# A change to a kernel

A Trainium2 kernel in raw Bass. Each change is traced through the code before it is run; then its result is given, and at the end why.

## The inputs

From the reference program:

~~~python
D_MODEL = 1024
BATCH = 1
SEQ = 512
DEPTH = 2
HEAD_DIM = 64
D_MIX = D_MODEL
N_META = 16
BLOCK = 128
PAD = BLOCK - N_META
ROPE_THETA = 500000.0
ROPE_DIM = HEAD_DIM // 4
NEG = -1e30
DSA_HEADS = 4
IDX_HEADS = 4
IDX_DIM = 64
TOPK_MAX = 256
FOX_HEADS = 4
GLA_HEADS = 4
GLA_DK = 64
GLA_DV = 128
GLA_RANK = 16
GLA_TAU = 16.0
GLA_CHUNK = 64
D_FF = ((8 * D_MODEL + 3 * 256 - 1) // (3 * 256)) * 256
IN_SPLITS = (
    DSA_HEADS * HEAD_DIM, HEAD_DIM, HEAD_DIM,
    IDX_HEADS * IDX_DIM, IDX_HEADS, IDX_DIM,
    FOX_HEADS * HEAD_DIM, FOX_HEADS * HEAD_DIM, FOX_HEADS * HEAD_DIM, FOX_HEADS,
    GLA_HEADS * GLA_DK, GLA_HEADS * GLA_DK, GLA_HEADS * GLA_DV, GLA_HEADS * GLA_DV, GLA_RANK,
)
N_IN = sum(IN_SPLITS)
kernel_name = 'hybrid_dsa_fox_gla_block'
_drawn_inputs = setup_inputs
def setup_inputs(seed: int = 0) -> dict:
    key = jax.random.key(seed)
    ks = jax.random.split(key, 16)
    f32 = jnp.float32
    def normal(k, shape, scale):
        return jax.random.normal(k, shape, f32) * scale
    def gain(k, shape):
        return 1.0 + 0.02 * jax.random.normal(k, shape, f32)
    return {
        'x': normal(ks[0], (BATCH, SEQ, D_MODEL), 1.0),
        'meta_tokens': normal(ks[1], (N_META, D_MODEL), 1.0),
        'attn_norm': gain(ks[2], (DEPTH, D_MODEL)),
        'w_in': normal(ks[3], (DEPTH, D_MODEL, N_IN), D_MODEL ** -0.5),
        'dsa_q_norm': gain(ks[4], (DEPTH, HEAD_DIM)),
        'dsa_k_norm': gain(ks[5], (DEPTH, HEAD_DIM)),
        'fox_q_norm': gain(ks[6], (DEPTH, HEAD_DIM)),
        'fox_k_norm': gain(ks[7], (DEPTH, HEAD_DIM)),
        'fox_f_bias': 2.0 + normal(ks[8], (DEPTH, FOX_HEADS), 0.1),
        'gla_gate_w2': normal(ks[9], (DEPTH, GLA_RANK, GLA_HEADS * GLA_DK), GLA_RANK ** -0.5),
        'gla_gate_b': normal(ks[10], (DEPTH, GLA_HEADS * GLA_DK), 0.1),
        'gla_out_norm': gain(ks[11], (DEPTH, GLA_DV)),
        'w_out': normal(ks[12], (DEPTH, D_MIX, D_MODEL), D_MIX ** -0.5),
        'ffn_norm': gain(ks[13], (DEPTH, D_MODEL)),
        'w_gate_up': normal(ks[14], (DEPTH, D_MODEL, 2 * D_FF), D_MODEL ** -0.5),
        'w_down': normal(ks[15], (DEPTH, D_FF, D_MODEL), D_FF ** -0.5),
    }
def setup_inputs(seed=0):
    import zlib
    import numpy as np
    out = dict(_drawn_inputs(seed))
    spreads = {}
    factors = {'dsa_q_norm': 8.0,
     'dsa_k_norm': 8.0,
     'fox_q_norm': 8.0,
     'fox_k_norm': 8.0,
     'gla_out_norm': 4.125}
    for name, (base, spread) in spreads.items():
        noise = np.random.default_rng([zlib.crc32(name.encode()), seed]).standard_normal(out[name].shape)
        drawn = base * np.exp(spread * noise) if base else spread * noise
        out[name] = jnp.asarray(drawn.astype(out[name].dtype))
    for name, factor in factors.items():
        out[name] = (out[name] * factor).astype(out[name].dtype)
    return out
~~~

## The kernel

This version passes the check below. Parts that the changes do not touch are left out, as marked.

~~~python
from contextlib import ExitStack
import numpy as np
import concourse.bass as bass
from concourse import mybir
F32 = mybir.dt.float32
F32R = mybir.dt.float32r
BF16 = mybir.dt.bfloat16
I32 = mybir.dt.int32
ALU = mybir.AluOpType
ACT = mybir.ActivationFunctionType
AX = mybir.AxisListType
DEPTH, D, SEQ, META = 2, 1024, 512, 16
NB = 5
BLK = -(-(META + SEQ) // NB)
N = -(-NB * BLK // 4) * 4
HALF = N // 2
NT = META + SEQ
CUT = NT // 2
QB = 128
NQ = 1 + SEQ // QB
KT = D // 128
FF = 2816
MF = FF // 128
# ... lines 24 to 28 left out
DKIK, IQ, SMALL, DQ, FQ, FK, FV, GQ, GK, GV, GG = 0, 1, 3, 4, 6, 8, 10, 12, 14, 16, 20
N_PROJ, N_OUT, N_GU, N_DN = 24, KT, 2, 3 * KT
UNITS = N_PROJ + N_OUT + N_GU + N_DN
U_OUT, U_GU, U_DN = N_PROJ, N_PROJ + N_OUT, N_PROJ + N_OUT + N_GU
STREAM = DEPTH * UNITS
DN_PARTS = (8, 8, 6)
GROUPS_7 = MF - 1
PAIRS = KT // 2
BLOCK = PAIRS * 128
RAW_B21, RAW_B11, RAW_B22, RAW_B12 = range(4)
SUM_P, SUM_V, SUM_R, SUM_T = range(4)
FORM_F1, FORM_F4, FORM_F5, FORM_F3 = range(4)
PRODUCTS = ("a22_b22", "f1_v", "a21_b12", "f5_r", "f3_b11", "a11_t", "f4_p")
# ... lines 42 to 45 left out
P_ATT, P_FFN, P_DQ, P_DK, P_FQ, P_FK, P_GO, P_GB, P_FB, P_W2 = 0, 8, 16, 17, 18, 19, 20, 21, 23, 24
# ... lines 47 to 84 left out
NORM_ORDER = [DKIK, DQ, DQ + 1, FQ, FQ + 1, FK, FK + 1] + [GV + h for h in range(4)]
# ... lines 86 to 138 left out
AUX_KINDS = ("prenorm", "norm", "rope", "turn_tile", "gate", "index", "logits", "turn", "meta_turn", "turn_k", "gla_att", "gla_out",
             "gla_kv", "back")
WIDE_KINDS = ("prenorm", "norm", "rope", "turn_tile", "gate", "turn_k", "gla_att", "gla_out")
# ... lines 142 to 149 left out
        before = {}
# ... lines 151 to 200 left out
def has_part(engine, step):
    if step[0] != "proj":
        return engine in ON[step[0]]
    _, k, hf, p = step
# ... lines 205 to 210 left out
ORDER, AUX, AUX_BEGUN = [], [], []
# ... lines 212 to 218 left out
SQUARES = {k: n for n, k in enumerate(NORM_ORDER)}
# ... lines 220 to 226 left out
TOKENS = [slice(0, NT)] * (DEPTH - 1) + [slice(META, META + SEQ)]
# ... lines 228 to 233 left out
        self.sq_ready = sem(f"sq_ready_of{l}")
        self.sq_whole = sem(f"sq_whole_of{l}")
        self.sq_split = sem(f"sq_split_of{l}")
        self.summed = sem(f"summed_of{l}")
# ... lines 238 to 275 left out
        self.sum_hi = sem(f"sum_hi_of{l}")
        self.sum_split = sem(f"sum_split_of{l}")
        self.acc_free = sem(f"acc_free_of{l}")
# ... lines 279 to 286 left out
        self.pv_summed = sem("pv_summed")
        self.rt_summed = sem("rt_summed")
        self.group_hi = sem("group_hi")
        self.group_lo = sem("group_lo")
        self.product_done = sem("product_done")
# ... lines 292 to 298 left out
        self.group_loaded = [sem(f"group_loaded{b}") for b in range(2)]
def loads_before(l, n):
    return l * ((GROUPS_7 + n % 2) // 2) + (n + 1) // 2
def hybrid_block(nc, hT, weights, groups, params, consts, out):
    with ExitStack() as ctx:
# ... lines 304 to 335 left out
        sqb = sb("sqb", [128, 2, N])
        with ExitStack() as split_sums:
            sum_parts = sb("sum_parts", [128, 2, N], F32R, split_sums)
        rnb = sb("rnb", [128, 2, N])
        rstd = sb("rstd", [128, NT])
# ... lines 341 to 411 left out
        half_done = sem("half_done")
# ... lines 413 to 418 left out
        sv = GroupSems(sem)
# ... lines 420 to 429 left out
        def wide(l, b):
            return two_banks(b, CUT) if len(PARTS[l]) == 2 else bank(b, SEQ)
        def tokens(l, ap):
            return halves(ap) if len(PARTS[l]) == 2 else ap[:, TOKENS[l]]
# ... lines 434 to 462 left out
        def group_slot(n):
            if n % 2:
                return raw4[:, 0], hi_a, sums_a, sums_lo_a, lo_raw_a
            return raw4[:, 1], hi_b, sums_b, sums_lo_b, lo_raw_b
# ... lines 467 to 474 left out
        def _(sp):
            def load_unit(n, b):
                sp.wait_ge(split_done, n + 1)
                sp.dma_start(raw[:, b].rearrange("p k n -> p (k n)"), weights[n]).then_inc(raw_loaded[b], 16)
# ... lines 479 to 481 left out
            load_unit(0, 0)
# ... lines 483 to 485 left out
            load_unit(1, 1)
            sp.dma_start(cst[:, C_BLK:], consts[:, C_BLK:]).then_inc(cst_loaded, 16)
            sp.dma_start(par_all[:, 0, P_FFN:], params[0, :, P_FFN:]).then_inc(par_rest, 16)
            for l in range(1, DEPTH):
                sp.dma_start(par_all[:, l], params[l]).then_inc(par_rest, 16)
            for b in range(2):
                load_unit(2 + b, b)
            for l in range(DEPTH):
                ev, g0 = layer[l], l * GROUPS_7
                def proj(k, hf, p):
                    load_unit(l * UNITS + k + 4, k % 2)
# ... lines 497 to 507 left out
                        row = at + 16 * hh
                        sp.dma_start(xnb[row:row + 16, 0], feat[ROPE_ROWS[hh], place(k)]).then_inc(ev.packed[n], 16)
                def spread(n):
                    sp.wait_ge(ev.roped, n + 1)
                    for k in ROPED[n]:
                        for hh in range(2):
                            row = group_rows(k)[1] + 16 * hh
                            sp.dma_start(feat[ROPE_ROWS[hh], place(k)], xnb[row:row + 16, 0]).then_inc(ev.spread[n], 16)
# ... lines 516 to 524 stand in the diff
                        sp.wait_ge(sv.forms_ready, (l + 1) * PAIRS)
                    else:
# ... lines 527 to 532 stand in the diff
                    if l < DEPTH - 1 and n == U_DN + 3:
                        sp.wait_ge(sv.hidden, (l + 1) * MF)
                        sp.dma_start(cst[:, C_COS:C_CAU], consts[:, C_COS:C_CAU]).then_inc(cst_loaded, 16)
            for k in range(KT):
                sp.wait_ge(layer[-1].acc_free, ACC_FFN + k + 1)
                if k < KT - 1:
                    sp.dma_start(out[k * 128:(k + 1) * 128, :], h[:, k, META:META + SEQ]).then_inc(stored, 16)
            rows, half = slice((KT - 1) * 128, KT * 128), SEQ // 2
            sp.dma_start(out[rows, 0:half], h[:, KT - 1, META:META + half]).then_inc(stored, 16)
            sp.wait_ge(layer[-1].acc_free, ACC_FFN + KT + 1)
# ... lines 543 to 545 left out
        def _(pool):
            pool.sem_inc(split_done, 2)
            def split_unit(n, b):
                pool.wait_ge(hi_done, n + 1)
                nc.gpsimd.tensor_tensor(wlo[:, b], raw[:, b], whi[:, b].bitcast(F32),
                                        ALU.subtract).then_inc(split_done, 1)
            for l in range(DEPTH):
                ev, g0 = layer[l], l * GROUPS_7
                split, zeroed = [2 + l * UNITS], [0]
                def proj(k, hf, p):
                    split_unit(l * UNITS + k + 2, k % 2)
# ... lines 557 to 564 left out
                def masks():
                    if l:
                        pool.wait_ge(half_done, 4 + 2 * l * UNITS)
# ... lines 568 to 616 left out
                def square(k):
                    pool.wait_ge(ev.sq_whole, SPLIT_SQUARES.index(k) + 1)
                    pool.wait_ge(ev.sq_ready, SQUARES[k] + 1)
                    nc.gpsimd.tensor_tensor(sq_parts[:, 0], sqb[:, 0], sq_parts[:, 1].bitcast(F32), ALU.subtract).then_inc(ev.sq_split, 1)
                do = dict(proj=proj, square_parts=square, masks=masks, clear_fox=clear_fox, spread_sums=spread_sums, clear_even=clear_even,
                          clear_gla_even=clear_gla_even, clear_gla_odd=clear_gla_odd)
                for b in range(2):
                    if l == 0:
# ... lines 625 to 633 stand in the diff
                        pool.wait_ge(half_done, l * (2 * UNITS) + 4 + 2 * (U_GU + 2))
                    elif n > 2:
                        pool.wait_ge(sv.product_done, len(PRODUCTS) * (g0 + n - 2))
# ... lines 637 to 642 stand in the diff
        def _(pe):
            pe.sem_inc(half_done, 4)
            for l in range(DEPTH):
                ev, par, g0 = layer[l], par_all[:, l], l * GROUPS_7
                ident, ones = cols(C_ID, 128), cols(C_ONE, 128)
                def job_begin(job):
                    p, _, before = AUX[l][job]
                    for q, n in before:
# ... lines 651 to 665 left out
                def unit_part(b, n, bank_no, hf, parts, x, order=range(KT), first=True, last=True, waits={}):
                    if hf == 0:
                        pe.wait_ge(hi_done, l * UNITS + (n + 1))
# ... lines 669 to 672 left out
                    if hf == 0:
                        pe.wait_ge(split_done, l * UNITS + (n + 3))
                    low_pass(n, b, bank_no, parts[hf], x, order, last).then_inc(half_done, 2 // len(parts))
# ... lines 676 to 679 left out
                def prenorm(which):
                    b0, done = job_begin(("prenorm", which))
                    if which == 0:
                        pe.wait_ge(h_done, l * KT + KT)
                    else:
                        pe.wait_ge(ev.sum_split, 1)
                        for hf, cut in enumerate(PARTS[l]):
                            for part in range(2):
                                ins = nc.tensor.matmul(bank(b0 + hf, cut.stop - cut.start), ones_r[:, 0:128],
                                                       sum_parts[:, part, cut], start=(part == 0), stop=(part == 1))
                        ins.then_inc(done, 1)
                        return
                    for hf, cut in enumerate(PARTS[0]):
                        ins = nc.tensor.matmul(bank(b0 + hf, cut.stop - cut.start), ones_r[:, 0:128].bitcast(F32), rnb[:, 0, cut],
                                               start=True, stop=True)
                    ins.then_inc(done, 1)
                def first_halves():
                    halves_now = proj_halves(l)[:3 if l else 2]
                    x_first = l * (2 * KT)
                    pe.wait_ge(hi_done, l * UNITS + 1)
# ... lines 700 to 714 left out
                    else:
                        for ks in (range(KT - 1), (KT - 1,)):
                            for n, hf in halves_now:
                                pe.wait_ge(layer[l - 1].acc_free, ACC_FFN + KT - 1 + PROJ_AT[l][(n, hf)] // 2)
                                pe.wait_ge(hi_done, l * UNITS + n + 1)
# ... lines 720 to 723 left out
                    for n, hf in halves_now:
                        pe.wait_ge(split_done, l * UNITS + (n + 3))
                        low_pass(n, n, PROJ_AT[l][(n, hf)], proj_cut(l, n, hf), x_tiles, range(KT), True).then_inc(half_done, 2 if proj_first(l, n) else 1)
                    return [("proj", n, hf, p) for n, hf in halves_now for p in range(PIECES)] + [("prenorm", 0)]
                def proj(k, hf, p):
# ... lines 729 to 731 left out
                    if p == 0:
                        if begins:
                            pe.wait_ge(hi_done, l * UNITS + (k + 1))
# ... lines 735 to 744 left out
                    if begins:
                        pe.wait_ge(split_done, l * UNITS + (k + 3))
                    for n in range(KT):
                        ins = nc.tensor.matmul(o, wlo[:, k % 2, n], xhi[:, n, cut], start=False, stop=(n == KT - 1))
                    ins.then_inc(half_done, 2 if proj_first(l, k) else 1)
# ... lines 750 to 775 left out
                def turn_tile(k):
# ... lines 777 to 781 left out
                    for i in range(NQ):
                        col = b0 * 512 + i * 128
                        of = tokens_of(i) if i else slice(0, QB)
# ... lines 785 to 921 left out
                def out(part):
                    if part < 2:
                        if part == 0:
                            pe.wait_ge(ev.feat_ready, 2 * N_PROJ)
                            pe.wait_ge(ev.gla_split, 4)
                        pe.wait_ge(hi_done, l * UNITS + (U_OUT + part + 1))
                        pe.wait_ge(split_done, l * UNITS + (U_OUT + part + 3))
# ... lines 929 to 944 left out
                    for n in range(2):
                        for hf in range(len(parts)):
                            ks = mixer_tiles[1] if (n, hf) in early else range(KT)
                            high_pass(n, n, 2 * n + hf, parts[hf], mix_tiles, ks, (n, hf) not in early)
                            low_pass(n, n, 2 * n + hf, parts[hf], mix_tiles, ks, True).then_inc(half_done, 2 // len(parts))
                do = dict(prenorm=prenorm, proj=proj, norm=norm, rope=rope, turn_tile=turn_tile, turn_k=turn_k, gate=gate,
# ... lines 951 to 957 left out
                with pe.Fori(1, N_OUT // 2) as j:
                    for b in range(2):
                        pe.wait_ge(ev.acc_free, j * 2 + (b + 1))
                        for hf in range(len(parts)):
                            unit_part(b, j * 2 + (U_OUT + b), 2 * b + hf, hf, parts, mix_tiles)
                for ks in (range(KT - 1), (KT - 1,)):
                    for n in range(2):
                        pe.wait_ge(ev.acc_free, N_OUT + n + 1)
                        pe.wait_ge(hi_done, l * UNITS + (U_GU + n + 1))
                        for hf in range(len(parts)):
# ... lines 968 to 978 stand in the diff
                width = HALF_WIDTH[l]
                pe.wait_ge(sv.forms_ready, (l + 1) * PAIRS)
                def even_x(cut):
                    return lambda i: (xhi[:, 2 * i, cut], xlo[:, 2 * i, cut])
                def odd_tiles(cut):
                    return lambda i: (xhi[:, 2 * i + 1, cut], xlo[:, 2 * i + 1, cut])
                def form(f):
                    return lambda i: (fhi[:, i, f, 0:width], flo[:, i, f, 0:width])
                def product(bank_no, high, low, x, begins):
                    for i in range(PAIRS):
                        of = slice(i * 128, (i + 1) * 128)
                        for t in range(2):
                            nc.tensor.matmul(bank(bank_no, width), high[:, of], x(i)[t], start=(begins and i == 0 and t == 0),
                                             stop=False, skip_group_check=True)
                    return [(low[:, i * 128:(i + 1) * 128], x(i)[0]) for i in range(PAIRS)]
                def low_products(bank_no, pairs):
                    for n, (low, x) in enumerate(pairs):
                        ins = nc.tensor.matmul(bank(bank_no, width), low, x, start=False, stop=(n == PAIRS - 1), skip_group_check=True)
                    return ins
                for n in range(1, GROUPS_7 + 1):
                    _, hi, _, sums_lo, lo_raw = group_slot(n)
                    at, seen = group_banks(n), 3 * (g0 + n - 1)
                    if n == 2:
                        pe.wait_ge(ev.acc_free, ACC_FFN)
                    elif n > 2:
                        pe.wait_ge(sv.gate_scaled, l * MF + n - 1)
                    pe.wait_ge(sv.group_hi, seen + 1)
                    rest = product(at["x"], hi[:, 1], lo_raw[:, 1], odd_tiles(t2), True)
                    pe.wait_ge(sv.group_lo, seen + 1)
                    low_products(at["x"], rest).then_inc(sv.product_done, 1)
                    pe.wait_ge(sv.group_hi, seen + 2)
                    rest = product(at["z"], hi[:, 3 + SUM_V], sums_lo[:, SUM_V], form(FORM_F1), True)
                    pe.wait_ge(sv.group_lo, seen + 2)
                    low_products(at["z"], rest).then_inc(sv.product_done, 1)
                    pe.wait_ge(sv.snapped, 2 * (g0 + n) - 1)
                    rest = product(at["x"], hi[:, 2], lo_raw[:, 2], even_x(t2), False)
                    low_products(at["x"], rest).then_inc(sv.product_done, 1)
                    pe.wait_ge(sv.group_hi, seen + 3)
                    rest = product(at["y"], hi[:, 3 + SUM_R], sums_lo[:, SUM_R], form(FORM_F5), True)
                    pe.wait_ge(sv.group_lo, seen + 3)
                    low_products(at["y"], rest).then_inc(sv.product_done, 1)
                    pe.wait_ge(sv.snapped, 2 * (g0 + n))
                    rest = product(at["z"], hi[:, 0], lo_raw[:, 0], form(FORM_F3), False)
                    low_products(at["z"], rest).then_inc(sv.product_done, 1)
                    rest = product(at["v"], hi[:, 3 + SUM_T], sums_lo[:, SUM_T], even_x(t1), True)
                    low_products(at["v"], rest).then_inc(sv.product_done, 1)
                    pe.wait_ge(sv.u_ready, g0 + n)
                    rest = product(at["y"], hi[:, 3 + SUM_P], sums_lo[:, SUM_P], form(FORM_F4), False)
                    low_products(at["y"], rest).then_inc(sv.product_done, 1)
                def hidden_tiles(k):
                    return hhi[:, k], hlo[:, k]
                pe.wait_ge(sv.gate_scaled, l * MF + GROUPS_7)
# ... lines 1031 to 1037 left out
                with pe.Fori(1, KT // 2) as j:
                    for b in range(2):
                        pe.wait_ge(ev.acc_free, j * 2 + (ACC_FFN + b - 1))
# ... lines 1041 to 1046 left out
        def _(act):
# ... lines 1048 to 1052 left out
            def x_high(k, gain, of=slice(0, NT)):
                nc.scalar.activation(xhi[:, k, of], h[:, k, of], ACT.Copy, scale=gain).then_inc(xhi_ready, 1)
            def square_of(k, slot, of=slice(0, NT)):
                return nc.scalar.activation(sqb[:, slot, of], h[:, k, of], ACT.Square)
            def round_slot(b):
                return nc.scalar.activation(whi[:, b], raw[:, b], ACT.Copy).then_inc(hi_done, 1)
# ... lines 1059 to 1070 left out
            for l in range(DEPTH):
                ev, par, g0 = layer[l], par_all[:, l], l * GROUPS_7
                half0 = l * (2 * UNITS) + 4
                raw0 = l * (8 * UNITS)
                own = [0]
                def round_unit(n, slot):
                    act.wait_ge(half_done, n * 2 + (half0 - 2))
                    act.wait_ge(raw_loaded[slot], (n - slot) * 8 + (raw0 + 16))
                    round_slot(slot)
                def chain(ins):
                    own[0] += 1
                    ins.then_inc(ev.act_step, 1)
                    act.wait_ge(ev.act_step, own[0])
# ... lines 1084 to 1092 left out
                def prenorm(which):
                    act.wait_ge(cst_loaded, 16)
                    m = l if which else 0
                    rsqrt_mean(("prenorm", which), D, rstd[:], m)
                    nc.scalar.activation(rstd[:, TOKENS[m]], rstd[:, TOKENS[m]], ACT.Exp, scale=-0.5).then_inc(ev.rstd_ready, 1)
# ... lines 1098 to 1142 left out
                def turn_tile(k):
                    b0, taken, _ = wait_done(("turn_tile", k))
# ... lines 1145 to 1158 left out
                def turn_k(t):
                    b0, taken, _ = wait_done(("turn_k", t))
                    nc.scalar.activation(k_gla[:, :, t * 128:(t + 1) * 128], turned(b0), ACT.Copy).then_inc(taken, 1)
                def gate_split():
# ... lines 1163 to 1166 left out
                    for row in (ROW_LR, 0):
                        nc.scalar.activation(lr_parts[row:row + RANK], feat[ROW_LR:ROW_LR + RANK, place(SMALL)],
                                             ACT.Copy).then_inc(ev.gate_hi, 1)
                def gate(t):
                    b0, taken, _ = wait_done(("gate", t))
                    nc.scalar.activation(halves(feat[:, place(GG + 2 + t)]), two_banks(b0), ACT.Identity,
                                         bias=par[:, P_GB + t:P_GB + t + 1]).then_inc(taken, 1)
# ... lines 1174 to 1188 left out
                def part(k):
                    act.wait_ge(ev.normed, NORMS[k] + 1)
                    if k < FK:
                        nc.scalar.activation(q_odd[64:128, k - FQ], feat[64:128, place(k)], ACT.Copy).then_inc(ev.parted, 1)
                        return
                    for hd in (2 * (k - FK), 2 * (k - FK) + 1):
                        r = head_rows(hd)
                        nc.scalar.activation(k_fox[r, hd], feat[r, place(k)], ACT.Copy).then_inc(ev.parted, 1)
                def even_q():
                    act.wait_ge(ev.decayed, 1)
                    act.wait_ge(ev.parted, 6)
                    nc.scalar.activation(feat[0:64, pair(FK)], feat[0:64, pair(GQ)], ACT.Copy).then_inc(ev.even_q_ready, 1)
# ... lines 1201 to 1210 left out
                def index(i, hd):
                    b0, taken, _ = wait_done(("index", i, hd))
# ... lines 1213 to 1233 left out
                def turn(g, i, hd):
                    b0, taken, _ = wait_done(("turn", g, i, hd))
# ... lines 1236 to 1238 left out
                    nc.scalar.activation(probs_t[:, t % 2, 0:i].rearrange("p j q -> p (j q)"), bank(b0, i * QB), ACT.Copy).then_inc(taken, 1)
                def meta_turn(g, i):
                    b0, taken, _ = wait_done(("meta_turn", g, i))
# ... lines 1242 to 1244 left out
                    nc.scalar.activation(p_meta_t[:, n % 2, rows], bank(b0, rows.stop), ACT.Copy).then_inc(taken, 1)
                def gla_out(c):
                    b0, taken, _ = wait_done(("gla_out", c))
                    for a in range(2):
                        ins = nc.scalar.activation(feat[:, place(GV + a):place(GV + a) + 3:2, block_of(c)], bank(b0 + a, 2 * BLK)
                                                   .rearrange("p (h t) -> p h t", h=2), ACT.Copy)
# ... lines 1251 to 1262 left out
                def mixed(g, i):
                    b0, _, _ = wait_done(("back", g, i))
# ... lines 1265 to 1268 left out
                    nc.scalar.activation(mix_hi[:, 2 * g:2 * g + 2, tokens_of(i)],
                                         bank(b0, 2 * QB).rearrange("p (t q) -> p t q", t=2)[:, :, rows_of(i)], ACT.Copy).then_inc(ev.mixed_hi, 1)
                def gla_mix(hd):
                    act.wait_ge(ev.gla_mixed, hd + 1)
                    nc.scalar.activation(mix_hi[:, 4 + hd], feat[:, place(GG + hd)], ACT.Copy).then_inc(ev.gla_hi, 1)
                do = dict(prenorm=prenorm, proj=proj, square=square, square_parts=square, norm=norm, split_k=split_k, split_q=split_q_hi, part=part, even_q=even_q,
                          turn_tile=turn_tile,
                          turn_k=turn_k, gate_split=gate_split, gate=gate, gate_log=gate_log, gate_exp=gate_exp, fox_log=fox_log,
                          index=index, logits=logits, turn=turn, meta_turn=meta_turn, mixed=mixed,
                          gla_out=gla_out, silu=silu, gla_mix=gla_mix)
                for step in ORDER[l][ACTE]:
                    do[step[0]](*step[1:])
                of = TOKENS[l]
                width = HALF_WIDTH[l]
# ... lines 1283 to 1288 stand in the diff
                    x_high(m, par[:, P_FFN + m:P_FFN + m + 1], of)
                    if m >= 2:
                        act.wait_ge(ev.summed, m - 1)
                    else:
                        wait_done(("norm", GV + 3))
                    square_of(m, m % 2, of).then_inc(ev.sq_ready, 1)
                    if m % 2:
                        if m > 1:
                            act.wait_ge(sv.forms_summed, l * PAIRS + m // 2)
                        nc.scalar.activation(odd_x[:, of], h[:, m, of], ACT.Copy,
# ... lines 1299 to 1323 stand in the diff
                def silu_gate(n):
                    act.wait_ge(sv.gate_scaled, l * MF + n + 1)
                    nc.scalar.activation(sg[:, of], sg[:, of], ACT.Silu).then_inc(sv.sg_ready, 1)
# ... lines 1327 to 1334 stand in the diff
                    if n > 1:
                        act.wait_ge(sv.gate_scaled, l * MF + n)
                    snapshot(n, "a22_b22", "x", s0[:, 0:width])
                    silu_gate(n - 1)
                    if n > 2:
                        act.wait_ge(sv.hidden, l * MF + n - 1)
                    snapshot(n, "f1_v", "z", s1[:, n % 2, 0:width])
                    if n < GROUPS_7:
                        sums_high(n + 1)
                act.wait_ge(sv.group_lo, 3 * (g0 + GROUPS_7 - 1) + 1)
                for k in range(EARLY_HID):
                    hidden_high(k)
                for n in (U_DN, U_DN + 1):
                    round_unit(n, n % 2)
                silu_gate(GROUPS_7)
                nc.scalar.preload_act_table_set("natural_log_exp_and_others")
                act.wait_ge(sv.product_done, len(PRODUCTS) * (g0 + GROUPS_7))
                for k in range(EARLY_HID, 2 * EARLY_HID):
                    hidden_high(k)
                round_unit(U_DN + 2, 0)
# ... lines 1355 to 1357 left out
                for m in range(KT):
                    for v in ahead.get(m, (3 * m + 2, 3 * m + 3, 3 * m + 4)):
                        if l < DEPTH - 1 or U_DN + v < UNITS:
                            round_unit(U_DN + v, v % 2)
                    act.wait_ge(ev.acc_free, ACC_FFN + m + 1)
                    if l < DEPTH - 1:
                        x_high(m, par[:, P_NEXT + m:P_NEXT + m + 1])
                        act.wait_ge(h_done, l * KT + (KT + m - 1))
                        square_of(m, m % 2).then_inc(ev.sq_ready, 1)
                    if m == 1:
                        round_unit(U_DN + 7, 1)
        @block.vector
        def _(dve):
            def x_low(k, gain, n, of=slice(0, NT)):
                dve.wait_ge(xhi_ready, n + 1)
                nc.vector.scalar_tensor_tensor(xlo[:, k, of], h[:, k, of], gain, xhi[:, k, of].bitcast(F32), ALU.mult,
                                               ALU.subtract).then_inc(x_ready, 1)
# ... lines 1375 to 1383 left out
            for l in range(DEPTH):
                ev, par, g0 = layer[l], par_all[:, l], l * GROUPS_7
                half0 = l * (2 * UNITS) + 4
                own = [0]
                def chain(ins):
                    own[0] += 1
                    ins.then_inc(ev.dve_step, 1)
                    dve.wait_ge(ev.dve_step, own[0])
                dve.sem_inc(ev.acc_free, 2)
# ... lines 1393 to 1399 left out
                def proj(k, hf, p):
# ... lines 1401 to 1404 left out
                    dve.wait_ge(half_done, half0 + (2 * k + hf + 1))
# ... lines 1406 to 1421 left out
                def rope(n):
# ... lines 1423 to 1429 left out
                    nc.vector.tensor_tensor(x, x, other, ALU.add).then_inc(ev.roped, 1)
                def split_k(m):
                    dve.wait_ge(ev.key_hi, 4 - 2 * m)
                    r = head_rows(m)
                    for hh in (m, 1 - m):
                        nc.vector.tensor_tensor(kk[head_rows(hh), 2 * m + 1, 0:NT], feat[r, place(DKIK), 0:NT],
                                                kk[r, 2 * m, 0:NT].bitcast(F32), ALU.subtract).then_inc(ev.key_split, 1)
                def split_q_lo(n):
# ... lines 1438 to 1440 left out
                    nc.vector.tensor_tensor(split_q(n)[head_rows(1 - hh)], feat[r, place(k), 0:NT], split_q(n)[r].bitcast(F32),
                                            ALU.subtract).then_inc(ev.query_split, 1)
# ... lines 1443 to 1446 left out
                def gate_sum(t):
                    for c in range(NB):
                        of = feat[:, place(GG + 2 + t), block_of(c)]
# ... lines 1450 to 1523 left out
                def select(i):
                    nk = keys_to(i)
                    sc = score[:, i % 2, 0:nk]
                    if nk - TOPK <= 16:
# ... lines 1528 to 1537 left out
                        nc.vector.scalar_tensor_tensor(sc, sc, NEG, causal_to(nk), ALU.mult, ALU.add).then_inc(ev.selected, 1)
                    else:
                        chain(nc.vector.tensor_scalar(score[:, i % 2, 0:nk], score[:, i % 2, 0:nk], TAKEN / 2, NEG, ALU.is_gt, ALU.mult))
                        nc.vector.tensor_tensor(score[:, i % 2, tokens_of(i)], score[:, i % 2, tokens_of(i)],
                                                causal16[:, NT - QB:], ALU.add).then_inc(ev.selected, 1)
                    dve.wait_ge(ev.selected, i)
                def logits(g, i, hd):
# ... lines 1545 to 1559 left out
                    nc.vector.tensor_tensor_reduce(probs[rows, u % 3, 0:nk], ps[rows, at:at + nk], hide, -1.0, -TAKEN,
                                                   ALU.add, ALU.min, stat[rows, 0, w:w + 1]).then_inc(taken, 1)
# ... lines 1562 to 1572 left out
                def mixed(g, i):
                    dve.wait_ge(ev.mixed_hi, GROUPS[l][(g, i)] + 1)
                    b0, taken, _ = wait_done(("back", g, i))
                    tiles = slice(2 * g, 2 * g + 2)
                    nc.vector.tensor_tensor(mix_lo[:, tiles, tokens_of(i)],
                                            bank(b0, 2 * QB).rearrange("p (t q) -> p t q", t=2)[:, :, rows_of(i)],
                                            mix_hi[:, tiles, tokens_of(i)].bitcast(F32), ALU.subtract).then_inc(taken, 1)
                def gla_att(c):
                    b0, taken, _ = wait_done(("gla_att", c))
# ... lines 1582 to 1615 left out
                def gla_lo(hd):
                    dve.wait_ge(ev.gla_mixed, hd + 1)
                    dve.wait_ge(ev.gla_hi, hd + 1)
                    nc.vector.tensor_tensor(mix_lo[:, 4 + hd], feat[:, place(GG + hd)], mix_hi[:, 4 + hd].bitcast(F32),
                                            ALU.subtract).then_inc(ev.gla_split, 1)
# ... lines 1621 to 1626 left out
                of = TOKENS[l]
                t1, t2 = TOKEN_HALVES[l]
                width = HALF_WIDTH[l]
                def forms(i):
                    gain = par[:, P_FFN + 2 * i:P_FFN + 2 * i + 1]
                    f = form_sum[:, :, 0:width]
                    dve.wait_ge(sv.odd_scaled, l * PAIRS + i + 1)
                    if i:
                        dve.wait_ge(sv.forms_hi, l * PAIRS + i)
                    chain(nc.vector.scalar_tensor_tensor(f[:, FORM_F1], h[:, 2 * i, t1], gain, odd_x[:, t1], ALU.mult, ALU.subtract))
                    nc.vector.tensor_tensor(f[:, FORM_F4], odd_x[:, t1], odd_x[:, t2], ALU.add)
                    chain(nc.vector.tensor_tensor(f[:, FORM_F5], f[:, FORM_F1], odd_x[:, t2], ALU.subtract))
                    nc.vector.scalar_tensor_tensor(f[:, FORM_F3], h[:, 2 * i, t2], gain, f[:, FORM_F5], ALU.mult,
                                                   ALU.add).then_inc(sv.forms_summed, 1)
                def forms_low(i):
                    f = form_sum[:, :, 0:width]
# ... lines 1643 to 1666 stand in the diff
                    nc.vector.tensor_tensor(sums[:, SUM_R], sums[:, SUM_P], raw_blocks[:, RAW_B22], ALU.add).then_inc(sv.rt_summed, 1)
                    dve.wait_ge(sv.rt_summed, 2 * (g0 + n) - 1)
                    nc.vector.tensor_tensor(sums[:, SUM_T], sums[:, SUM_R], raw_blocks[:, RAW_B12], ALU.add).then_inc(sv.rt_summed, 1)
                def raw_low(n):
                    raw_blocks, hi, _, _, lo_raw = group_slot(n)
                    dve.wait_ge(sv.group_hi, 3 * (g0 + n) - 2)
                    nc.vector.tensor_tensor(lo_raw[:], raw_blocks[:, RAW_B11:RAW_B12 + 1], hi[:, 0:3].bitcast(F32),
                                            ALU.subtract).then_inc(sv.group_lo, 1)
                def sums_low(n, a, hi_count):
                    _, hi, sums, sums_lo, _ = group_slot(n)
# ... lines 1677 to 1682 stand in the diff
                    nc.vector.tensor_tensor(u_part[:, 0:width], bank(group_banks(n)["y"], width), s0[:, 0:width], ALU.add).then_inc(sv.u_ready, 1)
                def up_second(n):
                    dve.wait_ge(sv.product_done, len(PRODUCTS) * (g0 + n - 1) + DONE["f3_b11"])
                    dve.wait_ge(sv.u_ready, g0 + n)
                    nc.vector.tensor_tensor(up[:, t2], bank(group_banks(n)["z"], width), u_part[:, 0:width], ALU.subtract)
                def gates(n):
                    at = group_banks(n)
                    dve.wait_ge(sv.product_done, len(PRODUCTS) * (g0 + n - 1) + DONE["f4_p"])
                    chain(nc.vector.tensor_tensor(w_part[:, 0:width], bank(at["y"], width), s0[:, 0:width], ALU.add))
                    chain(nc.vector.tensor_tensor(bank(at["v"], width), bank(at["v"], width), w_part[:, 0:width], ALU.subtract))
                    nc.vector.tensor_tensor(halves(sg[:, of]), two_banks(at["v"], width), halves(rstd[:, of]), ALU.mult).then_inc(sv.gate_scaled, 1)
                def up_first(n):
                    dve.wait_ge(sv.snapped, 2 * (g0 + n))
                    chain(nc.vector.tensor_tensor(up[:, t1], w_part[:, 0:width], s1[:, n % 2, 0:width], ALU.subtract))
                def hidden(n):
                    dve.wait_ge(sv.sg_ready, l * MF + n + 1)
                    nc.vector.tensor_tensor(hid[:, n, of], up[:, of], sg[:, of], ALU.mult).then_inc(sv.hidden, 1)
# ... lines 1700 to 1709 stand in the diff
                        dve.wait_ge(half_done, half0 + 2 * (U_GU + 1))
                        nc.vector.tensor_tensor(tokens(l, sg[:]), wide(l, 0), tokens(l, rstd[:]), ALU.mult).then_inc(sv.gate_scaled, 1)
                        dve.wait_ge(half_done, half0 + 2 * (U_GU + 2))
                        dve.wait_ge(sv.sg_ready, l * MF + 1)
                        nc.vector.tensor_tensor(tokens(l, hid[:, 0]), wide(l, 2), tokens(l, sg[:]), ALU.mult).then_inc(sv.hidden, 1)
                        dve.wait_ge(sv.hidden, l * MF + 1)
                        dve.sem_inc(ev.acc_free, 1)
                    else:
                        gates(n - 1)
                    if n < GROUPS_7:
                        rt_sums(n + 1)
# ... lines 1721 to 1723 left out
                    if n < GROUPS_7:
                        raw_low(n + 1)
# ... lines 1726 to 1729 left out
                    if n < GROUPS_7:
                        sums_low(n + 1, SUM_P, 3 * n + 2)
                    up_second(n)
                    if n < GROUPS_7:
                        sums_low(n + 1, SUM_R, 3 * n + 3)
                gates(GROUPS_7)
                up_first(GROUPS_7)
                hidden(GROUPS_7)
# ... lines 1738 to 1741 left out
                for m in range(KT):
                    dve.wait_ge(half_done, half0 + 2 * (U_DN + (m + 5 if m < 2 else 3 * (m + 1))))
                    scaled = (sg, up)[m % 2]
                    if l == DEPTH - 1 and m == KT - 1:
                        for a in (0, SEQ // 2):
                            of = slice(META + a, META + a + SEQ // 2)
                            chain(nc.vector.tensor_tensor(scaled[:, of], wide(l, 2 * (m % 2))[:, a:a + SEQ // 2], rstd[:, of], ALU.mult))
                            nc.vector.tensor_tensor(h[:, m, of], scaled[:, of], h[:, m, of], ALU.add).then_inc(ev.acc_free, 1)
                        continue
                    chain(nc.vector.tensor_tensor(tokens(l, scaled[:]), wide(l, 2 * (m % 2)), tokens(l, rstd[:]), ALU.mult))
                    nc.vector.tensor_tensor(h[:, m, of], scaled[:, of], h[:, m, of], ALU.add).then_inc(ev.acc_free, 1)
                    if l == DEPTH - 1:
                        continue
                    dve.wait_ge(ev.acc_free, ACC_FFN + m + 1)
                    x_low(m, par[:, P_NEXT + m:P_NEXT + m + 1], l * (2 * KT) + (2 * KT + m))
                    dve.wait_ge(ev.sq_ready, len(SQUARES) + KT + m + 1)
                    dve.wait_ge(h_done, l * KT + (KT + m))
                    nc.vector.tensor_tensor(rnb[:, 0, 0:NT], rnb[:, 0, 0:NT], sqb[:, m % 2, 0:NT], ALU.add).then_inc(h_done, 1)
# ... lines 1760 to 1855 left out
~~~

## The check

Each version is built for the chip and then run in the instruction-level simulator with its race detector on. The run must end, and the outputs must be finite and agree with the reference within bounds. A version can fail by a data race, a semaphore race, a deadlock, NaN or inf, wrong values, a read of memory that it has not written, or a refusal by the build. The simulator fills memory that was never written with NaN and refuses most reads of bytes that still belong to an earlier tile. The race detector takes semaphore waits and drains, with what follows from them, as order. Queue order serves between TensorE's matmuls and transposes, except in the row-tile case below; on another engine it does not order a compute instruction's write after an earlier compute instruction's read, whatever the distance. It also counts as data races, when nothing orders them, two engines on one PSUM bank and 32-partition quadrant, reads included; two matmuls from different row tiles of one tiling mode into one bank and quadrant; and two Pool instructions in which different Q7 cores both read or both write the same 16 partitions, the cores being counted from each operand's start partition. A wait on an engine's compute instruction covers its earlier compute instructions. Most reads of SBUF or PSUM bytes last written under another tensor's name are refused, padding included.

## Change 1, to the kernel above

~~~diff
--- before.py
+++ after.py
@@ -516,9 +516,7 @@
                 do = dict(proj=proj, gather=gather, spread=spread)
                 for step in ORDER[l][DMAE]:
                     do[step[0]](*step[1:])
-                for n in range(N_PROJ + 4, U_DN):
-                    load_unit(l * UNITS + n, n % 2)
-                for n in range(1, GROUPS_7 + 1):
+                def load_group(n):
                     if n == 1:
                         sp.wait_ge(ev.acc_free, 2 + 1)
                     elif n == 2:
@@ -527,6 +525,12 @@
                         sp.wait_ge(sv.group_lo, 3 * (g0 + n - 3) + 1)
                     sp.dma_start(group_slot(n)[0].rearrange("p b n -> p (b n)"),
                                  groups[l * GROUPS_7 + n - 1]).then_inc(sv.group_loaded[n % 2], 16)
+                for n in range(N_PROJ + 4, U_DN):
+                    load_unit(l * UNITS + n, n % 2)
+                    if n == U_OUT + 4:
+                        load_group(1)
+                for n in range(2, GROUPS_7 + 1):
+                    load_group(n)
                 sp.wait_ge(sv.product_done, len(PRODUCTS) * (g0 + GROUPS_7 - 1))
                 for n in range(U_DN, UNITS + (4 if l < DEPTH - 1 else 0)):
                     load_unit(l * UNITS + n, n % 2)
@@ -625,9 +629,7 @@
                         split_unit(b, b)
                 for step in ORDER[l][POOLE]:
                     do[step[0]](*step[1:])
-                for n in range(N_PROJ + 2, U_DN):
-                    split_unit(l * UNITS + n, n % 2)
-                for n in range(1, GROUPS_7 + 1):
+                def pv_sums(n):
                     raw_blocks, _, sums, _, _ = group_slot(n)
                     pool.wait_ge(sv.group_loaded[n % 2], 16 * loads_before(l, n))
                     if n == 2:
@@ -637,6 +639,12 @@
                     b21 = raw_blocks[:, RAW_B21:RAW_B21 + 1].broadcast_to([128, 2, BLOCK])
                     nc.gpsimd.tensor_tensor(sums[:, SUM_P:SUM_V + 1], raw_blocks[:, RAW_B11:RAW_B22 + 1], b21,
                                             ALU.add).then_inc(sv.pv_summed, 1)
+                for n in range(N_PROJ + 2, U_DN):
+                    split_unit(l * UNITS + n, n % 2)
+                    if n == U_OUT + 5:
+                        pv_sums(1)
+                for n in range(2, GROUPS_7 + 1):
+                    pv_sums(n)
                 for n in range(U_DN, UNITS + (2 if l < DEPTH - 1 else 0)):
                     split_unit(l * UNITS + n, n % 2)
         @block.tensor
@@ -968,11 +976,12 @@
                             for k in ks:
                                 pe.wait_ge(x_ready, l * (2 * KT) + (KT + k + 1))
                                 high_pass(n, n, 2 * n + hf, parts[hf], x_tiles, (k,), k == 0)
-                prenorm(1)
                 for n in range(2):
                     pe.wait_ge(split_done, l * UNITS + (U_GU + n + 3))
                     for hf in range(len(parts)):
                         low_pass(n, n, 2 * n + hf, parts[hf], x_tiles, range(KT), True).then_inc(half_done, 2 // len(parts))
+                    if n == 0:
+                        prenorm(1)
                 for q in range(RING):
                     pe.wait_ge(ev.job_taken[q], AUX_BEGUN[l][q])
                 t1, t2 = TOKEN_HALVES[l]
@@ -1283,6 +1292,20 @@
                 def forms_high(i):
                     act.wait_ge(sv.forms_summed, l * PAIRS + i + 1)
                     nc.scalar.activation(fhi[:, i, :, 0:width], form_sum[:, :, 0:width], ACT.Copy).then_inc(sv.forms_hi, 1)
+                def raw_high(n):
+                    raw_blocks, hi, _, _, _ = group_slot(n)
+                    act.wait_ge(sv.group_loaded[n % 2], 16 * loads_before(l, n))
+                    if n == 2:
+                        act.wait_ge(half_done, half0 + 2 * (U_GU + 2))
+                    elif n > 2:
+                        act.wait_ge(sv.product_done, len(PRODUCTS) * (g0 + n - 2))
+                    nc.scalar.activation(hi[:, 0:3], raw_blocks[:, RAW_B11:RAW_B12 + 1], ACT.Copy).then_inc(sv.group_hi, 1)
+                def sums_high(n):
+                    _, hi, sums, _, _ = group_slot(n)
+                    act.wait_ge(sv.pv_summed, g0 + n)
+                    nc.scalar.activation(hi[:, 3:5], sums[:, SUM_P:SUM_V + 1], ACT.Copy).then_inc(sv.group_hi, 1)
+                    act.wait_ge(sv.rt_summed, 2 * (g0 + n))
+                    nc.scalar.activation(hi[:, 5:7], sums[:, SUM_R:SUM_T + 1], ACT.Copy).then_inc(sv.group_hi, 1)
                 for m in range(KT):
                     round_unit(U_OUT + m + 2, m % 2)
                     act.wait_ge(ev.acc_free, 2 + m + 1)
@@ -1299,25 +1322,15 @@
                                              scale=par[:, P_FFN + m:P_FFN + m + 1]).then_inc(sv.odd_scaled, 1)
                     elif m:
                         forms_high(m // 2 - 1)
+                    if m == 5:
+                        raw_high(1)
+                    elif m == 6:
+                        sums_high(1)
                 act.wait_ge(ev.summed, KT)
                 nc.scalar.activation(sum_parts[:, 0, of], rstd[:, of], ACT.Copy).then_inc(ev.sum_hi, 1)
                 prenorm(1)
                 forms_high(PAIRS - 1)
                 nc.scalar.preload_act_table_set("silu_and_others")
-                def raw_high(n):
-                    raw_blocks, hi, _, _, _ = group_slot(n)
-                    act.wait_ge(sv.group_loaded[n % 2], 16 * loads_before(l, n))
-                    if n == 2:
-                        act.wait_ge(half_done, half0 + 2 * (U_GU + 2))
-                    elif n > 2:
-                        act.wait_ge(sv.product_done, len(PRODUCTS) * (g0 + n - 2))
-                    nc.scalar.activation(hi[:, 0:3], raw_blocks[:, RAW_B11:RAW_B12 + 1], ACT.Copy).then_inc(sv.group_hi, 1)
-                def sums_high(n):
-                    _, hi, sums, _, _ = group_slot(n)
-                    act.wait_ge(sv.pv_summed, g0 + n)
-                    nc.scalar.activation(hi[:, 3:5], sums[:, SUM_P:SUM_V + 1], ACT.Copy).then_inc(sv.group_hi, 1)
-                    act.wait_ge(sv.rt_summed, 2 * (g0 + n))
-                    nc.scalar.activation(hi[:, 5:7], sums[:, SUM_R:SUM_T + 1], ACT.Copy).then_inc(sv.group_hi, 1)
                 def snapshot(n, product, bank_name, to):
                     act.wait_ge(sv.product_done, len(PRODUCTS) * (g0 + n - 1) + DONE[product])
                     nc.scalar.activation(to, bank(group_banks(n)[bank_name], width), ACT.Copy).then_inc(sv.snapped, 1)
@@ -1327,8 +1340,6 @@
                 def hidden_high(k):
                     act.wait_ge(sv.hidden, l * MF + k + 1)
                     nc.scalar.activation(hhi[:, k, of], hid[:, k, of], ACT.Copy).then_inc(sv.hhi_ready, 1)
-                raw_high(1)
-                sums_high(1)
                 for n in range(1, GROUPS_7 + 1):
                     if n < GROUPS_7:
                         raw_high(n + 1)
@@ -1643,24 +1654,6 @@
                     dve.wait_ge(sv.forms_hi, l * PAIRS + i + 1)
                     nc.vector.tensor_tensor(flo[:, i, :, 0:width], f, fhi[:, i, :, 0:width].bitcast(F32),
                                             ALU.subtract).then_inc(sv.forms_ready, 1)
-                chain(nc.vector.memset(rstd[:], 0.0))
-                for m in range(KT):
-                    dve.wait_ge(half_done, half0 + 2 * (U_OUT + m + 1))
-                    nc.vector.tensor_tensor(tokens(l, h[:, m]), wide(l, 2 * (m % 2)), tokens(l, h[:, m]), ALU.add).then_inc(ev.acc_free, 1)
-                    dve.wait_ge(ev.acc_free, 2 + m + 1)
-                    x_low(m, par[:, P_FFN + m:P_FFN + m + 1], l * (2 * KT) + (KT + m), of)
-                    dve.wait_ge(ev.sq_ready, len(SQUARES) + m + 1)
-                    if m:
-                        dve.wait_ge(ev.summed, m)
-                    nc.vector.tensor_tensor(rstd[:, of], rstd[:, of], sqb[:, m % 2, of], ALU.add).then_inc(ev.summed, 1)
-                    if m % 2 and m < KT - 1:
-                        forms(m // 2)
-                    elif m and m % 2 == 0:
-                        forms_low(m // 2 - 1)
-                dve.wait_ge(ev.sum_hi, 1)
-                nc.vector.tensor_tensor(sum_parts[:, 1, of], rstd[:, of], sum_parts[:, 0, of].bitcast(F32), ALU.subtract).then_inc(ev.sum_split, 1)
-                forms(PAIRS - 1)
-                forms_low(PAIRS - 1)
                 def rt_sums(n):
                     raw_blocks, _, sums, _, _ = group_slot(n)
                     dve.wait_ge(sv.pv_summed, g0 + n)
@@ -1677,6 +1670,30 @@
                     dve.wait_ge(sv.group_hi, 3 * g0 + hi_count)
                     nc.vector.tensor_tensor(sums_lo[:, a:a + 2], sums[:, a:a + 2], hi[:, 3 + a:5 + a].bitcast(F32),
                                             ALU.subtract).then_inc(sv.group_lo, 1)
+                chain(nc.vector.memset(rstd[:], 0.0))
+                for m in range(KT):
+                    dve.wait_ge(half_done, half0 + 2 * (U_OUT + m + 1))
+                    nc.vector.tensor_tensor(tokens(l, h[:, m]), wide(l, 2 * (m % 2)), tokens(l, h[:, m]), ALU.add).then_inc(ev.acc_free, 1)
+                    dve.wait_ge(ev.acc_free, 2 + m + 1)
+                    x_low(m, par[:, P_FFN + m:P_FFN + m + 1], l * (2 * KT) + (KT + m), of)
+                    dve.wait_ge(ev.sq_ready, len(SQUARES) + m + 1)
+                    if m:
+                        dve.wait_ge(ev.summed, m)
+                    nc.vector.tensor_tensor(rstd[:, of], rstd[:, of], sqb[:, m % 2, of], ALU.add).then_inc(ev.summed, 1)
+                    if m % 2 and m < KT - 1:
+                        forms(m // 2)
+                    elif m and m % 2 == 0:
+                        forms_low(m // 2 - 1)
+                    if m == 5:
+                        rt_sums(1)
+                    elif m == 6:
+                        raw_low(1)
+                dve.wait_ge(ev.sum_hi, 1)
+                nc.vector.tensor_tensor(sum_parts[:, 1, of], rstd[:, of], sum_parts[:, 0, of].bitcast(F32), ALU.subtract).then_inc(ev.sum_split, 1)
+                forms(PAIRS - 1)
+                sums_low(1, SUM_P, 2)
+                forms_low(PAIRS - 1)
+                sums_low(1, SUM_R, 3)
                 def u_sum(n):
                     dve.wait_ge(sv.product_done, len(PRODUCTS) * (g0 + n - 1) + DONE["f5_r"])
                     dve.wait_ge(sv.snapped, 2 * (g0 + n) - 1)
@@ -1700,10 +1717,6 @@
                 def hidden_low(k):
                     dve.wait_ge(sv.hhi_ready, l * MF + k + 1)
                     nc.vector.tensor_tensor(hlo[:, k, of], hid[:, k, of], hhi[:, k, of].bitcast(F32), ALU.subtract).then_inc(sv.hid_ready, 1)
-                rt_sums(1)
-                raw_low(1)
-                sums_low(1, SUM_P, 2)
-                sums_low(1, SUM_R, 3)
                 for n in range(1, GROUPS_7 + 1):
                     if n == 1:
                         dve.wait_ge(ev.rstd_ready, 2)
~~~

### Trace

1. Hunks in order.
- SP: the group load becomes `load_group(n)`. `load_group(1)` moves to just after unit U_OUT+4. It touches `raw4[:, 0]` and `group_loaded[1]`.
- Pool: the sums become `pv_sums(n)`. `pv_sums(1)` moves to after the split of unit U_OUT+5. It touches `sums_a` and `pv_summed`.
- PE: `prenorm(1)` moves between the low passes of U_GU and U_GU+1. It touches `sum_parts` and the aux ring bank.
- ACT: `raw_high` and `sums_high` are defined earlier; their n=1 calls move to m=5 and m=6. They touch `hi_a` and `group_hi`; the old calls go.
- DVE: the out loop moves below `rt_sums`, `raw_low` and `sums_low`. `rt_sums(1)` goes to m=5, `raw_low(1)` to m=6, and the two `sums_low` calls surround `forms_low(PAIRS - 1)`. They touch `sums_a`, `lo_raw_a`, `sums_lo_a`, `rt_summed` and `group_lo`.

2. Constants. U_OUT=24, U_GU=32, U_DN=34, GROUPS_7=21. SP iterates n=28..33, so `n == U_OUT + 4` is its first trip. Pool iterates n=26..33, so `n == U_OUT + 5` is its fourth trip, n=29. Each n=1 call runs once, and the following loops start at 2, so no group is loaded or summed twice or missed. `loads_before(l, 1)` is 1 for l=0 and 11+1=12 for l=1; odd groups per layer are 11, so 16 and 192 are the right totals.

3. Can SP now block? `load_unit(28)` waits `split_done` 29 within the layer, that is, units up to 26 split. `load_group(1)` then waits `ev.acc_free >= 3`, the DVE's add for m=0. That add needs `half_done` for unit 24. PE's `out` runs units 24 and 25, whose loads come in the projection steps (`k + 4` reaches 27) and whose splits come in Pool's projection steps (`k + 2` reaches 25). Nothing there needs unit 28 or later, so SP proceeds. Units 29 to 33 queue behind the group only by a finite delay.

4. Pool. Trip 29 waits `hi_done` for unit 29, given by ACT at m=3 (`round_unit(U_OUT+m+2)`), which needs PE unit 27. Then `pv_sums(1)` waits `group_loaded[1]`, closed in step 3. Split 30 follows, and PE unit 30 needs it. The group load does not depend on unit 30, so no cycle forms here. The operand forms are unchanged: `SUM_P:SUM_V+1` from B11, B22 plus a broadcast B21, all in SBUF and all starting on the same partitions.

5. ACT and DVE interleaving, by hand.
- m=0: no new call. ACT rounds 26 and waits `acc_free` 3; DVE makes it.
- m=5, ACT: rounds 31 (PE unit 29 done), waits `acc_free` 8, squares, waits `forms_summed` 2, writes `odd_x`, then `raw_high(1)` waits the load and gives `group_hi` 3g0+1.
- m=5, DVE: `forms(2)` waits `odd_scaled` 3, incremented before `raw_high(1)`, and `forms_hi` 2, from ACT's m=4. Then `rt_sums(1)` waits `pv_summed` g0+1, which depends on split 29 only.
- m=6, ACT: rounds 32 (unit 30), waits `acc_free` 9. DVE reaches that add after `rt_sums(1)`. ACT then squares, does `forms_high(2)`, and `sums_high(1)` finds `pv_summed` and `rt_summed` 2(g0+1) already coming from finished work.
- m=6, DVE: waits the m=6 square, then `forms_low(2)` waits `forms_hi` 3, issued before `sums_high(1)`, and `raw_low(1)` waits `group_hi` 3g0+1. No wait points forward.
- m=7: neither engine has a new call; `sum_hi` then follows `summed` 8.

6. Tail. DVE gives `sum_split`, does `forms(3)` (`odd_scaled` 4 and `forms_hi` 3 both exist), then `sums_low(1, SUM_P, 2)` waits `group_hi` 3g0+2, from ACT m=6. `forms_low(3)` waits `forms_hi` 4, behind ACT's `prenorm(1)`, which waits PE. Does PE now reach its prenorm? First comes `split_done` for unit 32. Pool splits 32 after `hi_done` 33, from ACT m=6. Then the low pass and `prenorm(1)`, waiting `sum_split`, which DVE gave before `forms_low(3)`. Unit 33 is rounded by ACT at m=7, before ACT's own prenorm. The chain is acyclic.

7. Does moving the PE prenorm alter data order? It reads `sum_parts` behind `sum_split`, and ACT overwrites `rstd` only after that job is done. Scope nesting suggests `rnb` may reuse the `sum_parts` bytes; the printed DVE path to later `rnb` work goes through `rstd_ready >= 2`, which follows the PE read. The GU accumulators use banks 0 to 3 (`2 * n + hf`). Previously the unit 32 and 33 low passes followed prenorm while ACT could be reading its bank; now unit 33 does. Ring membership is left out, but the set of banks live together does not grow: high passes had already opened all GU accumulators before prenorm.

8. Counts with several waiters. `group_hi` is incremented by ACT alone as raw, P/V, R/T; `group_lo` by DVE alone as raw, P, R. `sums_low(1, SUM_P, 2)` and `(1, SUM_R, 3)` ask for exactly those. PE's `seen + 1..3` still match. SP's n=3 load waits `group_lo` 3g0+1, `raw_low(1)`. That instruction follows DVE's reads of B22 and B12 in `rt_sums`, follows Pool through `pv_summed`, and follows ACT through `group_hi`. So `raw4[:, 0]` is free then, and no wait on `group_loaded[1]` for the first load is still pending.

9. Reads against writers on slot a. `sums_low` for SUM_R reads what DVE itself wrote; `group_hi` 3 was reached only after ACT waited `rt_summed`, so completion is covered. The Trainium skill (VectorE: Perf Modes) warns that queue order alone does not protect such a read; the waits do. In layer 1, the previous layer's group 21 also used slot a; Pool and ACT reach it through the group load, which SP issues after the DVE's m=0 add, long after the DVE waited for all products of layer 0.

10. Earlier writes of slot a against other tenants. Formerly Pool's n=1 write followed split 33, hence PE unit 31, and ACT's write followed `acc_free` for m=7. Now `sums_a` can be written once PE unit 27 is done, `hi_a` after unit 29, and `lo_raw_a` after unit 30. Would these bytes be shared with `mix_hi`/`mix_lo`, which PE reads through unit 31, a race would follow. The allocations are in omitted lines. Printed hints: slot b has explicit guards (`forms_ready`, `half_done` of U_GU+2, and U_DN loads waiting for group 20), whereas the explicit guard of slot a's first load is `acc_free` 3, stating that it is free once attention is over and the first out tile is added. The new calls all stand behind that load. The printed lines show no sharing with `mix`, `xhi` or `whi`.

11. ACT's copies at m=5 and m=6 run before the silu preload; Copy is filler in every table set, per the Trainium skill (ScalarE: Activation LUTs). All definitions precede their first calls.

12. Weighing. No cycle, miscount or unordered read appears. The riskiest new access is Pool's early write of `sums_a`, ordered behind `sp.wait_ge(ev.acc_free, 2 + 1)` through `group_loaded`; its address is unseen, so a data race over shared bytes is the leftover danger. The forecast is a pass.

Verdict before the run: it passes the check (chance of passing: 76 in 100).

### Result

The version passed the check. It also gave the right result on a Trainium2 chip.

## Why change 1 passed

A near version deadlocked:

~~~text
DeadlockException: Deadlock detected!
simulate(): machine quiescent with 49 timeline(s) still parked — deadlock:
  core 0 I-11288: parked on SemWait { wait: SyncWait { sync_type: semaphore, id: 253, ant_name: Some("group_loaded1"), wait_mode: sem_ge_imm, wait_value: Some(16), wait_reg: None }, receive_overhead_ns: 8 }
  core 0 I-13821: parked on SemWait { wait: SyncWait { sync_type: semaphore, id: 240, ant_name: Some("pv_summed"), wait_mode: sem_ge_imm, wait_value: Some(1), wait_reg: None }, receive_overhead_ns: 7 }
[cut]
~~~

From that version to this one:

~~~diff
--- before.py
+++ after.py
@@ -517,7 +517,5 @@
                 for step in ORDER[l][DMAE]:
                     do[step[0]](*step[1:])
-                for n in range(N_PROJ + 4, U_DN):
-                    load_unit(l * UNITS + n, n % 2)
-                for n in range(1, GROUPS_7 + 1):
+                def load_group(n):
                     if n == 1:
                         sp.wait_ge(ev.acc_free, 2 + 1)
@@ -528,4 +526,10 @@
                     sp.dma_start(group_slot(n)[0].rearrange("p b n -> p (b n)"),
                                  groups[l * GROUPS_7 + n - 1]).then_inc(sv.group_loaded[n % 2], 16)
+                for n in range(N_PROJ + 4, U_DN):
+                    load_unit(l * UNITS + n, n % 2)
+                    if n == U_OUT + 4:
+                        load_group(1)
+                for n in range(2, GROUPS_7 + 1):
+                    load_group(n)
                 sp.wait_ge(sv.product_done, len(PRODUCTS) * (g0 + GROUPS_7 - 1))
                 for n in range(U_DN, UNITS + (4 if l < DEPTH - 1 else 0)):
~~~

The place that could most easily have broken is the loop between SP and Pool. Pool's `pv_sums(1)` now stands between the splits of units 29 and 30 and waits `group_loaded[1]`. SP's `load_unit(n)` waits `split_done` at `n + 1`; with the initial 2, unit 32 needs 33, so units up to 30 must be split.

In the near version SP ran all of `range(N_PROJ + 4, U_DN)` before any group load. It could issue units 28 to 31 and then park on unit 32, whose wait needs split 30. Pool was parked before that split, on the load SP had not reached. The message shows this: a wait on `group_loaded1` for 16 (likely Pool, or ACT in `raw_high(1)`) and one on `pv_summed` for 1 (likely DVE in `rt_sums(1)`).

Here `if n == U_OUT + 4:` with `load_group(1)` issues the group after unit 28. Unit 28 needs splits only up to 26, and the group needs only `acc_free` 3, the first output tile's add. Neither needs `pv_sums(1)`, so the cycle is cut.

The rule comes from the code's own waits and each queue's program order: a load must not queue behind a load that needs work its consumer does later.

The trace in hindsight. The forecast was right. Step 3 with step 4 decided it: SP reaches `load_group(1)` before any unit that needs split 30.

Step 5 is false in "which depends on split 29 only": `pv_sums(1)` also waits `group_loaded[1]`, the wait that closes the near version's cycle. Step 4 had stated it.

Steps 7 and 10 rested on left-out lines: the aux ring's banks and the addresses of slot a. The pass, with the race detector on, settles those doubts for this version in the simulator; the correct chip output is reported separately.

To carry over. When a consumer's wait is moved earlier in one queue, find the producer in its own queue and check every wait in front of it. None may need work that the consumer's queue does only after the moved wait.
